# A change to a kernel

A Trainium2 kernel in raw Bass. Each change is traced through the code before it is run; then its result is given, and at the end why.

## The inputs

From the reference program:

~~~python
D_MODEL = 1024
BATCH = 1
SEQ = 512
DEPTH = 2
N_HEADS = 16
HEAD_DIM = 64
A_HEADS = 8
B_HEADS = 8
MOBA_BLOCK = 256
MOBA_TOPK = 3
MOBA_Q_CHUNK = 64
IDX_HEADS = 16
IDX_DIM = 64
DSA_TOPK_MAX = 256
DSA_Q_CHUNK = 128
DILATED_PATTERNS = ((128, 1), (512, 4), (2048, 16))
REL_BUCKETS = 32
REL_MAX_DIST = 128
D_FF = 2816
CONV_WIDTH = 3
RMS_EPS = 1e-6
DEPTH_2 = 1
CTX_LEN = 256
GRID_W = 64
BRANCH_WIDTH = 512
N_BRANCH = 3
A_KV_HEADS = 2
WINDOW = 128
B_KV_HEADS = 2
C_HEADS = 4
C_DK = 128
C_DV = 128
CHUNK = 64
BLOCK = 128
CONV_W = 3
ROPE_THETA = 10000.0
AXIS_ROPE_DIM = HEAD_DIM // 2
N_MOD = 6
EPS = 1e-6
NEG_BIG = -1e30
PROJ_SIZES = (A_HEADS * HEAD_DIM, A_KV_HEADS * HEAD_DIM, A_KV_HEADS * HEAD_DIM,
              B_HEADS * HEAD_DIM, B_KV_HEADS * HEAD_DIM, B_KV_HEADS * HEAD_DIM,
              C_HEADS * C_DK, C_HEADS * C_DK, C_HEADS * C_DK, C_HEADS * C_DV, C_HEADS * C_DV,
              N_BRANCH * D_MODEL)
PROJ_WIDTH = sum(PROJ_SIZES)
def setup_inputs(seed=0):
    out = dict(first_inputs(seed))
    for name, value in second_inputs(seed + 1).items():
        if name != "x":
            out[name + "_2"] = value
    return out
def setup_inputs(seed=0):
    import zlib
    import numpy as np
    out = dict(_drawn_inputs(seed))
    spreads = {}
    factors = {'idx_k_norm': 4.696,
     'attn_norm': 2.96,
     'final_norm': 2.809,
     'ctx_2': 4.4,
     'b_mod_2': 2.826,
     'norm_mix_2': 7.284,
     'norm_ffn_2': 9.971,
     'sink_a_2': 8.0,
     'qn_b_2': 8.0,
     'kn_b_2': 8.0,
     'gn_c_2': 8.0,
     'b_dw_2': 23.633}
    for name, (base, spread) in spreads.items():
        noise = np.random.default_rng([zlib.crc32(name.encode()), seed]).standard_normal(out[name].shape)
        drawn = base * np.exp(spread * noise) if base else spread * noise
        out[name] = jnp.asarray(drawn.astype(out[name].dtype))
    for name, factor in factors.items():
        out[name] = (out[name] * factor).astype(out[name].dtype)
    return out
~~~

## The kernel

This version passes the check below. Parts that the changes do not touch are left out, as marked.

~~~python
import math
from contextlib import ExitStack
import numpy as np
import concourse.bass as bass
from concourse import mybir
F = mybir.dt.float32
R = mybir.dt.float32r
U8 = mybir.dt.uint8
ALU = mybir.AluOpType
ACT = mybir.ActivationFunctionType
AX = mybir.AxisListType
S = 512
D = 1024
KD = 8
DFF = 2816
HALF = 11
CTX = 256
EPS = 1e-6
BIG = 1e30
# ... lines 20 to 23 left out
N_SLOT = HALF * 128
SM = {}
# ... lines 26 to 32 left out
CN = {}
# ... lines 34 to 70 left out
class Queue:
    def __init__(self, sem):
        self.sem, self.n, self.items = sem, 0, []
    def put(self, fn, *waits, inc=1):
        self.items.append((flat(waits), fn, self.sem, inc))
        self.n += inc
        return (self.sem, self.n)
    def dma(self, fn, slot, *waits):
        slot[1] += 16
        self.items.append((flat(waits), fn, slot[0], 16))
        return (slot[0], slot[1])
    def run(self, eng):
        seen = {}
        for waits, fn, sem, inc in self.items:
# ... lines 85 to 89 left out
            if inc:
                ins.then_inc(sem, inc)
def flat(x):
    out = []
    for y in x:
        if y is None:
            continue
        if isinstance(y, list):
            out += flat(y)
        else:
            out.append(y)
    return out
# ... lines 102 to 105 left out
def build_in(nc, t, out, ctx, dbg, stop):
    def sem(name):
        return ctx.enter_context(nc.semaphore(name))
    PE, V, A, P, SP = (Queue(sem(f"s_{x}")) for x in ("pe", "dve", "act", "pool", "sp"))
    base0 = (nc.sbuf_base + 63) // 64 * 64
    top = [base0]
    def sb(name, shape, dt=F, at=None):
        n = int(np.prod(shape[1:])) * (1 if dt == U8 else 4)
        n = (n + 63) // 64 * 64
        if at is None:
            off = top[0]
            top[0] += n
        else:
            off = at
        assert off + n <= nc.sbuf_usable_end, (name, off + n)
        return nc.alloc_sbuf_tensor_at(name, list(shape), dt, offset=off)
    ps = [ctx.enter_context(nc.psum_tensor(f"ps{i}", [128, 1024], F)) for i in range(4)]
    bank = [ps[i // 2][:, (i % 2) * 512:(i % 2) * 512 + 512] for i in range(8)]
    free = [[] for _ in range(8)]
    def slot(name):
        return [sem(name), 0]
    XT = sb("XT", [128, KD, S])
    hH = sb("hH", [128, KD, S], R)
    hL = sb("hL", [128, KD, S], R)
    NR, NH = 3, 3
# ... lines 131 to 134 left out
    tails = [ring_at + i * N_SLOT * 4 + 4096 for i in range(NR + 2 * NH)]
# ... lines 136 to 139 left out
    sc1 = sb("sc1", [128, 64])
    mark0 = top[0]
    def C(name, a=0, b=None):
        lo, hi = CN[name]
        return cn[:, lo + a:(hi if b is None else lo + b)]
    def M(name, a=0, b=None):
        lo, hi = SM[name]
        return sm[:, lo + a:(hi if b is None else lo + b)]
    ident = C("ident")
    d_cn, d_sm, d_x, d_misc = slot("d_cn"), slot("d_sm"), slot("d_x"), slot("d_misc")
    t_sm = SP.dma(lambda e: e.dma_start(sm[:], t["smalls"]), d_sm)
    t_x = SP.dma(lambda e: e.dma_start(XT[:], t["xT"]), d_x)
    t_cn = SP.dma(lambda e: e.dma_start(cn[:], t["consts"]), d_cn)
# ... lines 153 to 161 left out
    def advance():
        while True:
            n = U["load"]
            if n < len(units) and (n < NR or (n - NR) in raw_free):
                kt, nc_ = size(n)
                name, i = units[n]
                dst = rawb[n % NR][:, :kt * nc_]
                src = t[name][i]
# ... lines 170 to 174 left out
            if n < U["load"] and n < U["take"] + 4:
                if U["hs"] < U["rel"] + NH:
                    k = U["hs"] % NH
                    kt, nc_ = size(n)
                    r, H, L = rawb[n % NR][:, :kt * nc_], wHb[k][:, :kt * nc_], wLb[k][:, :kt * nc_]
# ... lines 180 to 202 left out
    def mm(o, l, r, start, stop, *w, inc=0):
        return PE.put(lambda e: e.matmul(o, l, r, start=start, stop=stop), *w, inc=inc)
    def gemm_cols(name, i, parts, *w):
        n, H, L, tok = take(name, i)
        kt = size(n)[0]
        last = None
        for xH, xL, o, xt in parts:
            for k in range(kt):
                mm(o, H[:, k, :], xH(k), k == 0, False, tok, xt[k], *w)
                mm(o, H[:, k, :], xL(k), False, False)
                last = mm(o, L[:, k, :], xH(k), False, k == kt - 1, inc=int(k == kt - 1))
        release(n, last)
        return last
    def gemm_rows16(name, i, parts, *w):
        n, H, L, tok = take(name, i)
        last = None
        for xH, xL, o in parts:
            for k in range(KD):
                mm(o, xH(k), H[:, k, :], k == 0, False, tok, *w)
                mm(o, xH(k), L[:, k, :], False, False)
                last = mm(o, xL(k), H[:, k, :], False, k == KD - 1, inc=int(k == KD - 1))
        release(n, last)
        return last
    def copy(q, o, i, *w, scale=1.0):
        if q is A:
            return A.put(lambda e: e.activation(o, i, ACT.Copy, scale=scale), *w)
        if scale == 1.0:
            return q.put(lambda e: e.tensor_copy(o, i), *w)
        return q.put(lambda e: e.tensor_scalar(o, i, scale, None, ALU.mult), *w)
    def act(o, i, f, *w, **kw):
        return A.put(lambda e: e.activation(o, i, f, **kw), *w)
    def tt(q, o, a, b, op, *w):
        return q.put(lambda e: e.tensor_tensor(o, a, b, op), *w)
    def stt(o, a, s, b, op0, op1, *w):
        return V.put(lambda e: e.scalar_tensor_tensor(o, a, s, b, op0, op1), *w)
    def ts(q, o, a, s1, s2, op0, op1, *w):
        if s2 is None:
            return q.put(lambda e: e.tensor_scalar(o, a, s1, None, op0), *w)
        return q.put(lambda e: e.tensor_scalar(o, a, s1, s2, op0, op1), *w)
# ... lines 242 to 250 left out
    mn = sb("mn", [128, 16, 4])
    den = sb("den", [128, 16, 4])
# ... lines 253 to 257 left out
        return act(o, o, ACT.Exp, a, scale=-0.5), a
    def sumsq(x, n, ones, b, ready):
        a = act(sq[0][:, :n], x, ACT.Square, ready, sq_free[0])
        last = mm(bank[b][:, :n], ones, sq[0][:, :n], True, True, a, t_cn, free[b], inc=1)
# ... lines 262 to 273 left out
    def norm_scale(n, b=7):
        last = mm(bank[b][:, :n], C("ones"), ssum[:, :n], True, True, ss["tok"], t_cn, free[b], inc=1)
        ss["free"] = [last]
        r, a = rsqrt_of(rs[:, :n], bank[b][:, :n], D, last, rs_free[0])
        free[b] = [a]
        return r
    def norm_split(src, n, ready, gain, dH, dL, d_free, shift=None, gtok=None):
        r = norm_scale(n)
        toks = []
        for k in range(KD):
# ... lines 284 to 293 left out
            toks.append([c, d])
            rs_free[0] = [a]
        return toks
# ... lines 297 to 303 left out
    mm(bank[0][0:32, :], rel[:], oh[:, 0:512], True, True, ta, tb)
    a = mm(bank[1][0:32, 0:TOEP - 512], rel[:], oh[:, 512:TOEP], True, True, inc=1)
    a1 = tt(V, mrow[:, 0:512], bank[0][0:32, :], mrow[:, 0:512], ALU.add, a, tc)
    a2 = tt(V, mrow[:, 512:TOEP], bank[1][0:32, 0:TOEP - 512], mrow[:, 512:TOEP], ALU.add, a)
    free[0], free[1] = [a1], [a2]
    t_toep = SP.dma(lambda e: e.dma_start(t["toep"], mrow[:]), d_rel[3], a1, a2)
    advance()
    def toep_src(h):
        return bass.AP(t["toep"].tensor, h * TOEP, [[1, 128], [1, 512]])
    top[0] = mark1
    tm = [sb(f"tm{i}", [128, S]) for i in range(2)]
# ... lines 315 to 425 stand in the diff
        return x.rearrange("p (i n) -> p i n", n=128)[:, :, ::-1]
    def hk(z):
        return lambda k: z[:, k, :]
    xready = {k: [t_x] for k in range(KD)}
    h_done = [[]]
    for k in range(KD):
        add_square(XT[:, k, :], k, t_x)
    def add_x(m, b, tok, scale=None, w=None, square=True):
        if scale is None:
            a = tt(V, XT[:, m, :], bank[b], XT[:, m, :], ALU.add, tok, xready[m])
        else:
            a = stt(XT[:, m, :], bank[b], scale, XT[:, m, :], ALU.mult, ALU.add, tok, xready[m], w)
        free[b] = [a]
# ... lines 439 to 442 left out
    def pe_done():
        return (PE.sem, PE.n)
    dslots = {}
    def debug(name, ap, *w):
        if name in dbg:
            dslots[name] = slot("dbg_" + name)
            tk = SP.dma(lambda e: e.dma_start(dbg[name], ap), dslots[name], *w)
            SP.items.append(([tk], lambda e: None, None, 0))
            return tk
    def xdbg(name):
        tk = debug(name, XT[:], [xready[m] for m in range(8)])
# ... lines 454 to 462 left out
    def mod_unit():
# ... lines 464 to 469 left out
        W_, tok = mbuf[u % 4], m_tok.pop(u)
# ... lines 471 to 491 left out
    def mod_flush():
        flush_later()
        lo, hi = mod_state.get("from", 0), mod_state["n"]
# ... lines 495 to 503 left out
    top[0] = mark1
# ... lines 505 to 513 left out
    def ffn(layer, up, down, gain, taps, cw, cb, spare, start, shift=None, gtok=None, scale=None):
# ... lines 515 to 525 left out
        def conv(b, n, dst, tok, fr):
            off0, j0 = taps[0]
            assert off0 == 0
            a = act(dst, bank[b], ACT.Identity, tok, fr, t_sm, scale=M(cw, j0 * 44 + n, j0 * 44 + n + 1),
                    bias=M(cb, n, n + 1))
            for off, j in taps[1:]:
                w_ = M(cw, j * 44 + n, j * 44 + n + 1)
# ... lines 533 to 538 left out
        for half in range(2):
            g_tok = []
            for j in range(HALF):
# ... lines 542 to 549 left out
                s_ = act(sg[z][:], cg_[z][:], ACT.Silu, ag, ffn_free["sg"][z])
                ffn_free["cg"][z] = [s_]
                p_ = tt(P, sg[z][:], sg[z][:], cv[z][:], ALU.mult, s_, av)
# ... lines 553 to 556 left out
                g_tok.append([gh, gl])
                if spare:
                    while mod_state["loaded"] < min(end, mod_state["n"] + 4):
                        mod_load(mod_state["loaded"])
                    for _ in range(2 if j == 0 else 1):
                        mod_unit()
            h_done[0] = [pe_done()]
            for m in range(8):
                b = 4 + m % 3
                tk = gemm_cols(down, half * 8 + m, [(hk(gH), hk(gL), bank[b], g_tok)], free[b])
                add_x(m, b, tk, None if scale is None else scale(m), gtok, half == 1)
# ... lines 568 to 570 left out
        return [tk, ffn_free["sg"][0], ffn_free["sg"][1], [xready[m] for m in range(8)]]
    TAPS1 = ((0, 2), (1, 1), (2, 0))
    TAPS2 = ((0, 1), (1, 0), (-1, 2))
    def attn_load_bias(h, slot_i, row, need):
        return SP.dma(lambda e: e.dma_start(tm[slot_i][:], toep_src(row)), d_tm[slot_i], t_toep, need)
    top[0] = mark2
# ... lines 577 to 590 stand in the diff
                    gtok=t_sm)
    tk = gemm_cols("we", 0, [(hk(hH), hk(hL), bank[0], hw)], free[0])
    c0 = copy(V, kiT[:], bank[0], tk)
    free[0] = [c0]
    a = sumsq(kiT[:], S, C("blk"), 6, [c0])
    r, a = rsqrt_of(rs[:], bank[6], 64, a, rs_free[0])
    free[6] = [a]
    t_ki = stt(kiT[:], kiT[:], M("idxk"), rs[:], ALU.mult, ALU.mult, r, c0)
    rs_free[0] = [t_ki]
    tk = gemm_rows16("wi", 0, [(lambda k, i=i: hH[:, k, i * 128:i * 128 + 128], lambda k, i=i: hL[:, k, i * 128:i * 128 + 128],
                              bank[1][:, i * 16:i * 16 + 16]) for i in range(4)], hw, free[1])
    w64 = wiR[:].rearrange("p a b -> p (a b)")
    a = ts(V, w64, bank[1][:, 0:64], 0.25, None, ALU.mult, None, tk)
    free[1] = [a]
    tk = mm(bank[1][:, 0:64], C("anti"), w64, True, True, a, t_cn, free[1], inc=1)
    t_wi = copy(V, w64, bank[1][:, 0:64], tk)
    free[1] = [t_wi]
    t_qi = []
    for c in range(8):
        b = c % 4
        tk = gemm_cols("we", 1 + c, [(hk(hH), hk(hL), bank[b], hw)], free[b])
        a = copy((V, A)[c % 2], turned(qiT[:, c, :]), in_blocks(bank[b]), tk)
        free[b] = [a]
        t_qi.append(a)
# ... lines 615 to 617 left out
    for i in range(1, 4):
        W = 128 * (i + 1)
        prev = None
        for h in range(16):
            b, z = 4 + n % 3, n % 2
            p0 = 64 * (h % 2)
            tk = mm(bank[b][:, :W], qiT[p0:p0 + 64, h // 2, i * 128:i * 128 + 128], kiT[p0:p0 + 64, :W], True, True,
                    t_ki, t_qi[h // 2], free[b], inc=1)
            a = act(rl[z][:, :W], bank[b][:, :W], ACT.Relu, tk, sc_free[z], scale=0.125)
            free[b] = [a]
            w_ = wiR[:, i, h:h + 1]
            if h == 0:
                prev = ts(V, sco[i][:], rl[z][:, :W], w_, None, ALU.mult, None, a, t_wi)
            else:
                prev = stt(sco[i][:], rl[z][:, :W], w_, sco[i][:], ALU.mult, ALU.add, a, prev, t_wi)
            sc_free[z] = [prev]
# ... lines 634 to 640 stand in the diff
            src = sco[i]
            prev = t_sco[i]
            for r_ in range(KEEP // 8):
                a = V.put(lambda e, i=i: e.max(m8[:], sco[i][:]), prev)
                prev = V.put(lambda e, i=i: e.match_replace(sco[i][:], m8[:], sco[i][:], LOW), a)
                if r_ % 4 == 3:
                    yield None
            t_sco[i] = ts(V, sco[i][:], sco[i][:], -2e38, BIG, ALU.is_gt, ALU.mult, prev)
            yield None
    def v_unit(name, c, b, dst, key, *w):
        tk = gemm_cols(name, c, [(hk(hH), hk(hL), bank[b], hw)], free[b])
        j = c % 2
        a = copy(A, sq[j][:], bank[b], tk, sq_free[j])
        free[b] = [a]
        flush_later()
        def turn():
            z = 4 + j
            for i in range(4):
                x = PE.put(lambda e, o=bank[z][:, i * 128:i * 128 + 128], i_=sq[j][:, i * 128:i * 128 + 128]:
                           e.transpose(o, i_, ident), a, t_cn, free[z], inc=int(i == 3))
# ... lines 661 to 665 left out
    t_qk = {}
    for c in range(24):
# ... lines 668 to 670 left out
        if kind < 2:
            tk = gemm_cols("we", 9 + c, [(hk(hH), hk(hL), bank[b], hw)], free[b])
            flush_later()
            dst = (qT, kT)[kind][:, g * 4 + cc, :]
            a = copy(A, turned(dst) if kind == 0 else in_blocks(dst), in_blocks(bank[b]), tk,
                     scale=(-0.125, 1.0)[kind])
# ... lines 677 to 683 left out
    for _ in tki:
        pass
    h_done[0] = [pe_done()]
    def run_attn(heads, row0, masked):
        tmt = {}
        st = {"n": 0}
# ... lines 690 to 697 left out
        def qk(h, i):
            p0 = 64 * (h % 2)
            c = h // 2
            W = 128 * (i + 1)
            tok = [t_qk[(c // 4, 0, c % 4)], t_qk[(c // 4, 1, c % 4)]]
            return [(qT[p0:p0 + 64, c, i * 128:i * 128 + 128], kT[p0:p0 + 64, c, :W], 0, W, tok)]
        def bias(h, i):
            k, tok = tmt[h]
            bap = tm[k][:, 384 - 128 * i:512]
            if masked and i > 0:
                z = i % 2
                W = 128 * (i + 1)
                a = tt(P, bz[z][:, :W], bap, sco[i][:], ALU.add, tok, t_sco[i], bz_free[z])
                st["bz"] = (z, a)
                return bz[z][:, :W], [a]
            st["bz"] = None
            return bap, [tok]
        def fill(h, i, m):
            if st["bz"] is not None:
                bz_free[st["bz"][0]] = [m]
            if i == 3:
                k, _ = tmt[h]
                tm_free[k] = [m, st["bz"][1]] if st["bz"] else [m]
# ... lines 721 to 740 stand in the diff
            add_x(m, b, tk)
        h_done[0] = [tk]
        return tk
    tk = mix_out("wo0")
    start = [tk, t_mix]
    if stop > 1:
        fin = ffn(0, "up0", "dn0", att_gain("ffn0"), TAPS1, "cw0", "cb0", True, start)
    xdbg("x1")
    if stop > 2:
        hw = norm_split(lambda k: XT[:, k, :], S, lambda k: xready[k], att_gain("attn1"), hk(hH), hk(hL), h_done[0])
        for c in range(24):
            b = c % 4
            kind, cc = c // 8, c % 8
            if kind < 2:
                tk = gemm_cols("wq1", c, [(hk(hH), hk(hL), bank[b], hw)], free[b])
                dst = (qT, kT)[kind][:, cc, :]
                a = copy(A, turned(dst) if kind == 0 else in_blocks(dst), in_blocks(bank[b]), tk, fin,
                         scale=(-0.125, 1.0)[kind])
                free[b] = [a]
                t_qk[(cc // 4, kind, cc % 4)] = a
            else:
                v_unit("wq1", c, b, vR[:, :, cc * 128:cc * 128 + 128], (cc // 4, kind, cc % 4), fin)
# ... lines 763 to 779 stand in the diff
            a = stt(XT[:, k, :], XT[:, k, :], M("final", k, k + 1), rs[:], ALU.mult, ALU.mult, r, xready[k])
            xready[k] = [a]
            add_square(XT[:, k, :], k, a)
        rs_free[0] = [a]
        tmod = mod_state["tok"]
        gm = sc1[:, 8:16]
        gc = sc1[:, 16:24]
        gf = sc1[:, 24:32]
        g1 = stt(gm, modT[:, 8:16, 0], 1.0, M("mix2"), ALU.add, ALU.mult, tmod, t_sm)
        g2 = stt(gc, modT[:, 8:16, 1], 1.0, M("mix2"), ALU.add, ALU.mult, tmod, t_sm)
        g3 = stt(gf, modT[:, 32:40, 0], 1.0, M("ffn2"), ALU.add, ALU.mult, tmod, t_sm)
        qn8 = ts(V, sc1[:, 32:33], M("qn"), -0.125, None, ALU.mult, None, t_sm)
        nsk = ts(V, sc1[:, 40:48], M("sink"), -1.0, None, ALU.mult, None, t_sm)
        smalls2 = [g1, g2, g3, qn8, nsk]
        f0 = fence()
        join(f0, V, A, P, PE)
# ... lines 796 to 823 stand in the diff
            add_square(ctxT[:, k, :], k, t_ctx)
        hc = norm_split(lambda k: ctxT[:, k, :], CTX, lambda k: [t_ctx], lambda k: gc[:, k:k + 1], hk(hcH),
                        hk(hcL), None, shift=lambda k: modT[:, k, 1:2], gtok=smalls2)
        hboth = [hw, hc]
        hcl = [hc[k] for k in range(KD)]
        def both(b0, b1):
            return [(hk(hH), hk(hL), bank[b0], hw), (hk(hcH), hk(hcL), bank[b1][:, :CTX], hcl)]
        def b128(b, c):
            return bank[b][:, c * 128:c * 128 + 128]
        def b3(x, n):
            return x.rearrange("p (i d) -> p i d", i=n)
        def head_norm(x, n, gain, w, b=7):
            a = sumsq(x, n, C("blk"), b, w)
            r, a1 = rsqrt_of(rs[:, :n], bank[b][:, :n], 64, a, rs_free[0])
            free[b] = [a1]
            a = stt(x, x, gain, rs[:, :n], ALU.mult, ALU.mult, r, w)
            rs_free[0] = [a]
# ... lines 841 to 851 stand in the diff
        def rope(dst, x, w):
            b = 4 + rope_n[0] % 2
            j = rope_n[0] % 2
            rope_n[0] += 1
            a = mm(bank[b], C("rot"), x, True, True, w, t_cn, free[b], inc=1)
            u = tt(V, hf[j][:], bank[b], ropes[:, 1, :], ALU.mult, a, t_rope, hf_free[j])
            free[b] = [u]
            c = tt(P, dst, x, ropes[:, 0, :], ALU.mult, w, t_rope)
            d = tt(P, dst, dst, hf[j][:], ALU.add, c, u)
            hf_free[j] = [d]
            return a, d
        t_k2, t_v2, t_q2 = {}, {}, {}
        for g, (kT2, vR2, uk, uv) in enumerate(((akT, avR, 4, 5), (bkT, bvR, 10, 11))):
            tk = gemm_cols("win", uk, both(0, 1), free[0], free[1])
            a = copy(A, qtmp[g], bank[0], tk, qt_free[g])
            c = copy(A, kT2[:, S:], bank[1][:, :CTX], tk)
            free[0], free[1] = [a], [c]
            if g == 1:
                a = head_norm(qtmp[g], S, M("kn"), [a])
                c = head_norm(kT2[:, S:], CTX, M("kn"), [c])
            x1, x2 = rope(kT2[:, 0:S], qtmp[g], [a])
            qt_free[g] = [x1, x2]
            t_k2[g] = [x2, c]
            tk = gemm_cols("win", uv, both(2, 3), free[2], free[3])
# ... lines 876 to 882 stand in the diff
                tk = gemm_cols("win", (0, 6)[g] + c, [(hk(hH), hk(hL), bank[b], hw)], free[b])
                a = copy(A, qtmp[j], bank[b], tk, qt_free[j], scale=(-0.125, 1.0)[g])
                free[b] = [a]
                if g == 1:
                    a = head_norm(qtmp[j], S, sc1[:, 32:33], [a, qn8])
                x1, x2 = rope((aqT, bqT)[g][:, c, :], qtmp[j], [a])
# ... lines 889 to 895 stand in the diff
            g, h = h // 8, h % 8
            p0 = 64 * (h // 4)
            q = (aqT, bqT)[g][p0:p0 + 64, h % 4, i * 128:i * 128 + 128]
            k = (akT, bkT)[g][p0:p0 + 64, :]
            tok = [t_q2[(g, h % 4)], t_k2[g]]
            if g == 1:
                return [(q, k[:, 0:512], 0, 512, tok), (q, k[:, 512:768], 512, 256, tok)]
            lo, hi = local(i)
            out_ = [(q, k[:, 512:768], 0, 256, tok), (q, k[:, lo * 128:lo * 128 + 256], 256, 256, tok)]
            if hi - lo == 2:
                out_.append((q, k[:, hi * 128:hi * 128 + 128], 512, 128, tok))
            return out_
        def bias2(h, i):
            if h >= 8:
                return None
# ... lines 911 to 933 stand in the diff
        decR = sb("decR", [128, 2, 1024], R)
        uR = sb("uR", [128, 2, 128], R, at=tails[0])
        lmask = [sb(f"lmask{i}", [128, 8 - i, 128], U8, at=tails[1 + i]) for i in range(2)]
        zc = [sb(f"zc{i}", [128, 768]) for i in range(2)]
        vc = sb("vc", [128, 768])
# ... lines 939 to 942 left out
        vr = sb("vr", [128, 6, 128])
        qts = [sb(f"qt{i}", [128, S]) for i in range(2)]
        E4 = sb("E4", [128, 4, 4, 128])
        Z = [in_blocks(ssum[:, :]), in_blocks(hf[1][:, :])]
        scT = in_blocks(hf[0][:, :])
        qa = [in_blocks(sq[i][:, :]) for i in range(2)]
        st8 = [sb(f"st{i}", [128, 3, 128], at=tails[3 + i]) for i in range(3)]
        def state(d, c):
            n_ = 4 * d + c
            return st8[n_ // 3][:, n_ % 3, :]
        def mask(n_):
            return lmask[n_ // 8][:, n_ % 8:n_ % 8 + 1, :].to_broadcast([128, 4, 128])
# ... lines 955 to 967 left out
        z_tk, vc_tk, q_tk, s_tk = {}, {}, {}, {}
# ... lines 969 to 990 left out
        for _ in projections(0):
            pass
        lf_fr, kd_fr, kc_fr, vr_fr, qa_fr, st_fr, sc_fr2 = [], [], [[], []], [], [[], []], [[], []], []
        t6_fr, e_free, z_f = [], [t_lm], [[], []]
        sc_t = None
        for h in range(4):
            gen = projections(h + 1) if h < 3 else iter(())
            qt = in_blocks(qts[h % 2][:, :])
            v_t = None
            qa_t, st_t, kc_t = {}, {}, {}
            for d in range(2):
                zt = z_tk[(h, d)]
                x = act(t6[:], zc[d][:], ACT.Abs, zt, t6_fr)
                x = act(t6[:], t6[:], ACT.Exp, x, scale=-1.0)
                x = act(t6[:], t6[:], ACT.Ln, x, bias=1.0)
                lf_t = stt(lfc[:], zc[d][:], 0.0, t6[:], ALU.min, ALU.subtract, x, zt, lf_fr, kd_fr)
                x = tt(V, t6[:], lfc[:], zc[d][:], ALU.subtract, lf_t)
                z_fr[d] = [x]
                kc_t[d] = act(kcc[d][:], t6[:], ACT.Exp, x, kc_fr[d])
                x = V.put(lambda e: e.tensor_reduce(f6r[:], lfc[:, :].rearrange("p (c n) -> p c n", n=128), AX.X,
# ... lines 1011 to 1017 stand in the diff
                    x = PE.put(lambda e, o=o, i_=lfc[:, c * 128:c * 128 + 128]: e.transpose(o, i_, ident), lf_t,
                               free[2], free[3], inc=int(c == 5))
                lf_fr = [x]
                a1 = copy(A, lfH[:, 0:4, :], b3(bank[2], 4), x)
                a2 = copy(A, lfH[:, 4:6, :], b3(bank[3][:, :CTX], 2), x)
                b1 = tt(V, lfL[:, 0:4, :], b3(bank[2], 4), lfH[:, 0:4, :].bitcast(F), ALU.subtract, a1)
                b2 = tt(V, lfL[:, 4:6, :], b3(bank[3][:, :CTX], 2), lfH[:, 4:6, :].bitcast(F), ALU.subtract, a2)
                free[2], free[3] = [b1], [b2]
                lr_t = [a1, a2, b1, b2]
                for c in range(6):
                    o = b128(6, c) if c < 4 else b128(7, c - 4)
                    xk = PE.put(lambda e, o=o, i_=kcc[d][:, c * 128:c * 128 + 128]: e.transpose(o, i_, ident), kc_t[d],
                                free[6], free[7], inc=int(c == 5))
                next(gen, None)
                mm(bank[4], uR[:, d, :], lfH[:, 0:4, :], True, False, lr_t, free[4], t_u)
                mm(bank[4], uR[:, d, :], lfL[:, 0:4, :], False, True)
                mm(bank[5][:, :CTX], uR[:, d, :], lfH[:, 4:6, :], True, False, free[5])
                x = mm(bank[5][:, :CTX], uR[:, d, :], lfL[:, 4:6, :], False, True, inc=1)
                e1 = act(t6[:, 0:S], bank[4], ACT.Exp, x, kc_t[d])
                e2 = act(t6[:, S:768], bank[5][:, :CTX], ACT.Exp, x)
# ... lines 1038 to 1070 left out
                if d == 1:
                    zi_tok = tt(P, Z[0], in_blocks(kcc[0][:, 0:S]), in_blocks(kcc[1][:, 0:S]), ALU.add, kc_t[0],
                                kc_t[1], z_f[0])
                    for c in range(4):
                        y = mm(b128(2, c), Z[0][:, c, :], qt[:, c, :], True, True, zi_tok, q_tk[h], free[2],
                               inc=int(c == 3))
# ... lines 1077 to 1082 left out
                for grp in range(2):
# ... lines 1084 to 1086 left out
                    for m_ in range(4):
# ... lines 1088 to 1104 left out
                        for c in range(4):
                            x = mm(b128(pb, c), zz[:, c, :], zz[:, c, :], True, True, w1, w2, free[pb],
                                   inc=int(c == 3))
# ... lines 1108 to 1118 left out
            for c in range(4):
                mm(b128(2, c), vr[:, c, :], scT[:, c, :], True, False, v_t, sc_t, free[2])
                mm(b128(2, c), state(0, c), qa[0][:, c, :], False, False, st_t[0], qa_t[0])
                x = mm(b128(2, c), state(1, c), qa[1][:, c, :], False, True, st_t[1], qa_t[1], inc=1)
            vr_fr, sc_fr2 = [x], [x]
# ... lines 1124 to 1130 left out
            y = stt(rs[:], bank[2], M("gn"), rs[:], ALU.mult, ALU.mult, r, x)
            free[2] = [y]
            y = tt(P, yc[:, h, :], yc[:, h, :], rs[:], ALU.mult, y, s_tk[h])
            rs_free[0] = [y]
        tk = debug("yc", yc[:], y)
        f2 = fence()
        join(f2, V, A, P, PE)
        top[0] = mark3
        yH, yL = sb("yH", [128, 12, S], R), sb("yL", [128, 12, S], R)
        acc = [rs, sb("acc1", [128, S])]
# ... lines 1141 to 1151 stand in the diff
        n = 0
        for m in range(8):
            j = m % 2
            for br in range(3):
                z = n % 2
                n += 1
                tk = gemm_cols("win", 32 + 8 * br + m, [(hk(hH), hk(hL), bank[z], hw)], free[z])
                g_ = act(gt[z][:], bank[z], ACT.Sigmoid, tk, gt_f[z])
                free[z] = [g_]
                tk = gemm_cols("wbr", 8 * br + m, [(lambda k, br=br: yH[:, 4 * br + k, :],
                                                    lambda k, br=br: yL[:, 4 * br + k, :], bank[2 + z],
                                                    ty[4 * br:4 * br + 4])], free[2 + z])
                if br == 0:
                    a = tt(V, acc[j][:], bank[2 + z], gt[z][:], ALU.mult, tk, g_, acc_f[j])
                    free[2 + z], gt_f[z] = [a], [a]
                    prev = a
                else:
                    a = tt(V, tmp[z][:], bank[2 + z], gt[z][:], ALU.mult, tk, g_, tmp_f[z])
                    free[2 + z], gt_f[z] = [a], [a]
                    prev = tt(P, acc[j][:], acc[j][:], tmp[z][:], ALU.add, a, prev)
# ... lines 1172 to 1177 left out
        h_done[0] = [tk]
# ... lines 1179 to 1195 left out
        tk = SP.dma(lambda e, k=k: e.dma_start(out[:, k, :], XT[:, k, :]), d_out, a)
# ... lines 1197 to 1201 left out
    def _(e):
        SP.run(e)
    @blk.tensor
    def _(e):
        PE.run(e)
    @blk.vector
    def _(e):
        V.run(e)
    @blk.scalar
    def _(e):
        A.run(e)
    @blk.gpsimd
    def _(e):
# ... lines 1215 to 1217 left out
    def put(name, v):
        c[:, CN[name][0]:CN[name][1]] = v
# ... lines 1220 to 1269 left out
def pack(w, kt=None):
    K, N = w.shape
    return np.ascontiguousarray(w.reshape(K // 128, 128, N // 128, 128).transpose(2, 1, 0, 3)).reshape(
        N // 128, 128, K)
def cols(v):
    return v.reshape(-1, 128).T
def lay(i):
# ... lines 1277 to 1279 left out
    def put(name, v):
        sm[:, SM[name][0]:SM[name][1]] = v
# ... lines 1282 to 1297 left out
    put("sink", np.broadcast_to(g["sink_a_2"].reshape(1, 8), (128, 8)))
# ... lines 1299 to 1302 left out
    o["ctxT"] = np.ascontiguousarray(g["ctx_2"][0].T.reshape(8, 128, CTX).transpose(1, 0, 2))
    o["rel"] = np.concatenate([g["rel_bias"], g["rel_bias"]], 1)
    we = g["w_in_even"][0]
    o["we"] = np.concatenate([pack(np.concatenate([we[:, 4096:4160], we[:, 4096:4160]], 1)), pack(we[:, 3072:4096]),
                              pack(we[:, :3072])], 0)
    o["wi"] = np.ascontiguousarray(we[:, 4160:4176].reshape(8, 128, 16).transpose(1, 0, 2)).reshape(1, 128, 128)
    o["wq1"] = pack(g["w_in_odd"][0])
    for l in range(2):
        o[f"wo{l}"] = pack(g["w_o"][l])
        o[f"up{l}"] = pack(g["w_up"][l])
        o[f"dn{l}"] = np.concatenate([pack(g["w_down"][l][:1408]), pack(g["w_down"][l][1408:])], 0)
    o["wmod"] = pack(g["w_mod_2"][0])
    wi = g["w_in_2"][0]
# ... lines 1316 to 1322 stand in the diff
    return o
def kernel(**inputs):
    import concourse.bacc as _bacc
    from concourse.bass_utils import run_bass_kernel_spmd as _run
    nc = _bacc.Bacc("TRN2", target_bir_lowering=False, num_devices=1)
    arrays = lay(inputs)
    t = {k: nc.dram_tensor(f"in_{k}", v.shape, mybir.dt.from_np(v.dtype), kind="ExternalInput").ap()
         for k, v in arrays.items()}
    t["toep"] = nc.dram_tensor("toep", (32, TOEP), F, kind="Internal").ap()
    out = nc.dram_tensor("out_y", (128, KD, S), F, kind="ExternalOutput").ap()
    build(nc, t, out)
    r = _run(nc, [{f"in_{k}": v for k, v in arrays.items()}], core_ids=[0])
    y = r.results[0]["out_y"]
    return np.ascontiguousarray(y.transpose(2, 1, 0)).reshape(1, S, D)
~~~

## The check

Each version is built for the chip and then run in the instruction-level simulator with its race detector on. The run must end, and the outputs must be finite and agree with the reference within bounds. A version can fail by a data race, a semaphore race, a deadlock, NaN or inf, wrong values, a read of memory that it has not written, or a refusal by the build. The simulator fills memory that was never written with NaN and refuses most reads of bytes that still belong to an earlier tile.

## Change 1, to the kernel above

~~~diff
--- before.py
+++ after.py
@@ -315,111 +315,121 @@
     d_tm = [slot(f"d_tm{i}") for i in range(2)]
     Sp = [sb(f"Sp{i}", [128, S]) for i in range(2)]
     Pr = [sb(f"Pr{i}", [128, S]) for i in range(2)]
-    PT = [sb(f"PT{i}", [128, S]) for i in range(2)]
-    Sp_free, Pr_free, PT_free = [[], []], [[], []], [[], []]
+    Pr.append(sb("Pr2", [128, S]))
+    PT_at = top[0]
+    PT = [sb(f"PT{i}", [128, 4, S]) for i in range(2)]
+    Sp_free, Pr_free, PT_free = [[], []], [[], [], []], [[], []]
     tm_free = [[], []]
-    stat_free = [[]]
     mark2 = top[0]
-    def attention(items, width2, qk, bias, vblk, init, finish, sink=None, fill=None):
+    def fence():
+        return [(q.sem, q.n) for q in (PE, V, A, P)]
+    def join(f, *qs):
+        for q in qs:
+            q.items.append((flat([f]), lambda e: None, None, 0))
+    def attention(items, wide, lead, qk, bias, slots, vpair, init, finish, fill=None):
         st = {}
         n = len(items)
-        for step in range(n + 2):
+        pend = []
+        heads = -1
+        for step in range(n + 4):
+            for f_ in pend:
+                f_()
+            pend = []
             if step < n:
-                h, i, nb = items[step]
-                W = nb * 128
+                h, i = items[step]
+                W = 128 * len(slots(h, i))
                 sbk = step % 2
                 S_ps = ps[sbk]
                 fr = free[2 * sbk] + free[2 * sbk + 1]
                 last = None
                 for lhsT, rhs, col, w_, tok in qk(h, i):
                     last = mm(S_ps[:, col:col + w_], lhsT, rhs, True, True, tok, fr, inc=1)
-                j = step % 2
+                j, jp = step % 2, step % 3
                 bi = bias(h, i)
                 mcol = mn[:, h:h + 1, i]
                 ini = init(h)
                 if bi is None:
-                    assert isinstance(ini, float)
-                    m = V.put(lambda e, o=mcol, x=S_ps[:, :W]: e.tensor_reduce(o, x, AX.X, ALU.min), last,
-                              stat_free[0])
-                    src, sfree = S_ps[:, :W], True
+                    m = V.put(lambda e, o=mcol, x=S_ps[:, :W]: e.tensor_reduce(o, x, AX.X, ALU.min), last)
+                    src = S_ps[:, :W]
                 else:
                     bap, btok = bi
-                    m = V.put(lambda e, o=Sp[j][:, :W], x=S_ps[:, :W], y=bap, c=mcol, ini=ini:
+                    if lead:
+                        copy(V, Sp[j][:, 0:1], ini, Sp_free[j])
+                    m = V.put(lambda e, o=Sp[j][:, lead:lead + W], x=S_ps[:, :W], y=bap, c=mcol, ini=ini:
                               e.tensor_tensor_reduce(o, x, y, 1.0, ini, ALU.add, ALU.min, c),
-                              last, btok, Sp_free[j], stat_free[0])
-                    src, sfree = Sp[j][:, :W], False
+                              last, btok, Sp_free[j])
+                    src = Sp[j][:, :lead + W]
                     free[2 * sbk] = free[2 * sbk + 1] = [m]
-                x = act(Pr[j][:, :W], src, ACT.Exp, m, Pr_free[j], stat_free[0], scale=-1.0, bias=mcol,
+                x = act(Pr[jp][:, :lead + W], src, ACT.Exp, m, Pr_free[jp], scale=-1.0, bias=mcol,
                         accum_out=den[:, h:h + 1, i])
-                if sfree:
+                if bi is None:
                     free[2 * sbk] = free[2 * sbk + 1] = [x]
                 else:
                     Sp_free[j] = [x]
                 if fill is not None:
                     fill(h, i, m)
-                st[step] = dict(x=x, m=m)
+                st[step] = dict(x=x)
             if 1 <= step <= n:
-                q = step - 1
-                h, i, nb = items[q]
-                j = q % 2
-                if width2:
+                h, i = items[step - 1]
+                W = 128 * len(slots(h, i))
+                p_ = Pr[(step - 1) % 3][:, lead:lead + W]
+                dcol = den[:, h:h + 1, i]
+                a = V.put(lambda e, d_=dcol: e.reciprocal(d_, d_), st[step - 1]["x"])
+                st[step - 1]["p"] = ts(V, p_, p_, dcol, None, ALU.mult, None, a)
+            if step >= 3 and step - 3 < n and items[step - 3][1] == 3:
+                h = items[step - 3][0]
+                heads += 1
+                ob = 6 + heads % 2
+                z = heads % len(PT)
+                cover = {}
+                for i in range(4):
+                    for b in slots(h, i):
+                        cover.setdefault(b, []).append(i)
+                order = sorted(cover, key=lambda b: -len(cover[b]))
+                assert len(cover[order[0]]) == 4
+                for b in order:
+                    lo, hi = 128 * cover[b][0], 128 * cover[b][-1] + 128
+                    vap, vtok = vpair(h, b)
+                    last = mm(bank[ob][:, lo:hi], vap, PT[z][:, b, lo:hi], b == order[0], b == order[-1],
+                              st["pt"], vtok, free[ob], inc=int(b == order[-1]))
+                PT_free[z] = [last]
+                st["pt"] = []
+                free[ob], then = finish(h, ob, last)
+                pend.append(then)
+            if 2 <= step <= n + 1:
+                q = step - 2
+                h, i = items[q]
+                j, jp = q % 2, q % 3
+                z = (heads + 1) % len(PT)
+                if wide:
                     T_ps, tb_ = ps[2], [4, 5]
                 else:
                     T_ps, tb_ = ps[2][:, 512 * j:512 * j + 512], [4 + j]
-                last = None
-                for b in range(nb):
-                    last = PE.put(lambda e, o=T_ps[:, b * 128:b * 128 + 128], x=Pr[j][:, b * 128:b * 128 + 128]:
-                                  e.transpose(o, x, ident), st[q]["x"], t_cn, [free[z] for z in tb_],
-                                  inc=int(b == nb - 1))
-                Pr_free[j] = [last]
-                eq = (V, A)[q % 2]
-                c = copy(eq, PT[j][:, :nb * 128], T_ps[:, :nb * 128], last, PT_free[j])
-                for z in tb_:
-                    free[z] = [c]
-                st[q]["pt"] = c
-            if step >= 2:
-                q = step - 2
-                h, i, nb = items[q]
-                j = q % 2
-                ob = 6 + h % 2
-                last = None
-                for b in range(nb):
-                    vap, vtok = vblk(h, i, b)
-                    last = mm(bank[ob][:, i * 64:i * 64 + 64], PT[j][:, b * 128:b * 128 + 128], vap, b == 0,
-                              b == nb - 1, st[q]["pt"], vtok, free[ob] if i == 0 else None, inc=int(b == nb - 1))
-                PT_free[j] = [last]
-                if i == 3:
-                    ds = []
-                    if sink is not None:
-                        s_ = sink(h)
-                        a = ts(V, sc1[:, 0:4], mn[:, h, :], s_, None, ALU.add, None, st[q]["m"], t_sm, sink_free[0])
-                        a = act(sc1[:, 4:8], sc1[:, 0:4], ACT.Exp, a)
-                        a = tt(V, den[:, h, :], den[:, h, :], sc1[:, 4:8], ALU.add, a, st[q]["x"])
-                        sink_free[0] = [a]
-                        ds = [a]
-                    a = V.put(lambda e, x=den[:, h, :]: e.reciprocal(x, x), st[q]["x"], ds)
-                    o3 = bank[ob][:, 0:256].rearrange("p (i d) -> p i d", i=4)
-                    dd = den[:, h:h + 1, :].rearrange("p a i -> p i a").to_broadcast([128, 4, 64])
-                    a = tt(V, finish(h), o3, dd, ALU.mult, a, last)
-                    free[ob] = [a]
-                    st["done"] = a
-        stat_free[0] = [st["done"]]
-        return st["done"]
-    sink_free = [[]]
-    def rows_to_cols(src, nchunk, dH, dL, ready, d_free, rows=None):
-        toks = []
-        for c in range(nchunk):
-            b = c % 4
-            last = None
-            for i in range(4):
-                last = PE.put(lambda e, o=bank[b][:, i * 128:i * 128 + 128], x=src(i, c): e.transpose(o, x, ident),
-                              ready, t_cn, free[b], inc=int(i == 3))
-            x = (rows or in_blocks)(bank[b])
-            a = copy(A, in_blocks(dH(c)), x, last, d_free)
-            d = tt(V, in_blocks(dL(c)), x, in_blocks(dH(c)).bitcast(F), ALU.subtract, a, d_free)
-            free[b] = [d]
-            toks.append([a, d])
-        return toks
+                bs = slots(h, i)
+                for n_ in range(len(bs)):
+                    c_ = n_ * 128
+                    last = PE.put(lambda e, o=T_ps[:, c_:c_ + 128], x=Pr[jp][:, lead + c_:lead + c_ + 128]:
+                                  e.transpose(o, x, ident), st[q]["p"], t_cn, [free[y] for y in tb_],
+                                  inc=int(n_ == len(bs) - 1))
+                Pr_free[jp] = [last]
+                runs = []
+                for n_, b in enumerate(bs):
+                    if runs and b == runs[-1][1] + runs[-1][2]:
+                        runs[-1][2] += 1
+                    else:
+                        runs.append([n_, b, 1])
+                cs_ = []
+                for n_, b, w_ in runs:
+                    eq = (A, V)[q % 2]
+                    cs_.append(copy(eq, PT[z][:, b:b + w_, i * 128:i * 128 + 128],
+                                    T_ps[:, n_ * 128:(n_ + w_) * 128].rearrange("p (b n) -> p b n", n=128), last,
+                                    PT_free[z]))
+                for y in tb_:
+                    free[y] = list(cs_)
+                st["pt"] = st.get("pt", []) + cs_
+        for f_ in pend:
+            f_()
+        return fence()
     def in_blocks(x):
         return x.rearrange("p (i n) -> p i n", n=128)
     def turned(x):
@@ -577,14 +587,13 @@
     qT = sb("qT", [128, 8, S])
     kT = sb("kT", [128, 8, S])
     vR = sb("vR", [128, 4, D])
-    mixed = sb("mixed", [128, 4, D])
-    kiT = PT[0]
+    kiT = Pr[2]
     wiR = sb("wiR", [128, 4, 16])
     sco = [None] + [sb(f"sco{i}", [128, 128 * (i + 1)]) for i in range(1, 4)]
     m8 = sb("m8", [128, 8])
     rl = Pr
     bz = sq
-    qiT = mixed[:, :, :].rearrange("p a b -> p (a b)").rearrange("p (c n) -> p c n", c=8)
+    qiT = sb("qiT", [128, 8, S], at=PT_at)
     def att_gain(name):
         return lambda k: M(name, k, k + 1)
     hw = norm_split(lambda k: XT[:, k, :], S, lambda k: xready[k], att_gain("attn0"), hk(hH), hk(hL), None,
@@ -634,7 +643,6 @@
             n += 1
         prev = tt(V, sco[i][:, W - 128:W], sco[i][:, W - 128:W], C("causal"), ALU.add, prev, t_cn)
         t_sco[i] = prev
-    qi_free = [tk]
     topk_prog = []
     def topk_steps():
         for i in range(1, 4):
@@ -721,20 +729,27 @@
                 later = [x for x in heads if x not in tmt]
                 if later:
                     need(later[0])
-        def vblk(h, i, b):
+        def vpair(h, b):
             c = h // 2
-            return vR[:, b, h * 64:h * 64 + 64], [t_qk[(c // 4, 2, c % 4)]]
-        return attention([(h, i, i + 1) for h in heads for i in range(4)], False, qk, bias, vblk, lambda h: BIG,
-                         lambda h: mixed[:, :, h * 64:h * 64 + 64], fill=fill)
+            return vR[:, b, c * 128:c * 128 + 128], [t_qk[(c // 4, 2, c % 4)]]
+        def finish(h, ob, tok):
+            p0, c = 64 * (h % 2), h // 2
+            x = turned(bank[ob][p0:p0 + 64, :])
+            H, L = in_blocks(hH[p0:p0 + 64, c, :]), in_blocks(hL[p0:p0 + 64, c, :])
+            a = copy(A, H, x, tok, h_done[0])
+            free_ = []
+            def low():
+                d = tt(V, L, x, H.bitcast(F), ALU.subtract, a, h_done[0])
+                free_.append(d)
+                mt[c] += [a, d]
+            return free_, low
+        return attention([(h, i) for h in heads for i in range(4)], False, 0, qk, bias,
+                         lambda h, i: list(range(i + 1)), vpair, lambda h: BIG, finish, fill)
     bz_free = sq_free
-    free[6] = free[6] + qi_free
-    free[7] = free[7] + qi_free
-    V.put(lambda e: e.memset(sc1[:, 60:61], 0.0), qi_free)
+    mt = [[] for _ in range(8)]
     t_mix = run_attn(list(range(8)), 0, False)
     t_mix = run_attn(list(range(8, 16)), 0, True)
-    debug("mixed0", mixed[:], t_mix)
     def mix_out(wo):
-        mt = rows_to_cols(lambda i, c: mixed[:, i, c * 128:c * 128 + 128], 8, hk(hH), hk(hL), t_mix, h_done[0], turned)
         for m in range(8):
             b = 4 + m % 3
             tk = gemm_cols(wo, m, [(hk(hH), hk(hL), bank[b], mt)], free[b])
@@ -763,17 +778,12 @@
         flush_later()
         h_done[0] = [pe_done()]
         for f_ in (tm_free, Sp_free, Pr_free, PT_free):
-            f_[0], f_[1] = f_[0] + flat([fin]), f_[1] + flat([fin])
-        stat_free[0] = stat_free[0] + flat([fin])
+            f_[:] = [y + flat([fin]) for y in f_]
+        mt = [[] for _ in range(8)]
         t_mix = run_attn(list(range(16)), 16, False)
         tk = mix_out("wo1")
         fin = ffn(1, "up1", "dn1", att_gain("ffn1"), TAPS1, "cw1", "cb1", True, [tk, t_mix])
         xdbg("x2")
-    def fence():
-        return [(q.sem, q.n) for q in (PE, V, A, P)]
-    def join(f, *qs):
-        for q in qs:
-            q.items.append((flat([f]), lambda e: None, None, 0))
     if stop > 3:
         r = norm_scale(S)
         for k in range(KD):
@@ -796,28 +806,29 @@
         top[0] = mark1
         hcH = sb("hcH", [128, KD, CTX], R)
         hcL = sb("hcL", [128, KD, CTX], R)
-        mixed2 = sb("mixed2", [128, 4, D])
+        mixed2 = sb("mixed2", [128, 8, S])
         yc_at = top[0]
         yc = sb("yc", [128, 4, S])
         mark3 = top[0]
-        Sp = [sb(f"Sq{i}", [128, 768]) for i in range(2)]
-        Pr = [sb(f"Pq{i}", [128, 768]) for i in range(2)]
-        PT = [sb(f"PU{i}", [128, 768]) for i in range(2)]
+        Sp = [sb(f"Sq{i}", [128, 641]) for i in range(2)]
+        Pr = [sb(f"Pq{i}", [128, 768]) for i in range(3)]
+        PT = [sb("PU", [128, 6, S])]
         aqT = sb("aqT", [128, 4, S])
         bqT = sb("bqT", [128, 4, S])
         akT, bkT = sb("akT", [128, 768], at=yc_at), sb("bkT", [128, 768])
-        avR, bvR = sb("avR", [128, 6, 128]), sb("bvR", [128, 6, 128])
+        avR, bvR = [[sb(f"{x}{i}", [128, 3, 128], at=tails[2 * (x == "bvR") + i]) for i in range(2)]
+                    for x in ("avR", "bvR")]
         ropes = sb("ropes", [128, 2, S], at=yc_at + 3072)
         band = sb("band", [128, 1152])
         d_b2 = [slot(f"d_b2{i}") for i in range(5)]
         ctxT = mixed2[:, :, :].rearrange("p a b -> p (a b)")[:, 0:2048].rearrange("p (k n) -> p k n", k=8)
-        qtmp = [mixed2[:, 2, 0:512], mixed2[:, 2, 512:1024]]
+        qtmp = [mixed2[:, 4, :], mixed2[:, 5, :]]
         qt_free = [[], []]
         t_ctx = SP.dma(lambda e: e.dma_start(ctxT, t["ctxT"]), d_b2[0], f0)
         t_rope = SP.dma(lambda e: e.dma_start(ropes[:], t["ropes"]), d_b2[1], f0)
         t_band = SP.dma(lambda e: e.dma_start(band[:], t["band"]), d_b2[2], f0)
         for z in (Sp_free, Pr_free, PT_free):
-            z[0], z[1] = [], []
+            z[:] = [[] for _ in z]
         hw = norm_split(lambda k: XT[:, k, :], S, lambda k: xready[k], lambda k: gm[:, k:k + 1], hk(hH), hk(hL),
                         h_done[0], shift=lambda k: modT[:, k, 0:1], gtok=smalls2)
         for k in range(KD):
@@ -841,11 +852,11 @@
             return a
         def turn6(dst, src, b0, b1, *w):
             for c in range(6):
-                o = b128(b0, c) if c < 4 else b128(b1, c - 4)
+                o = b128((b0, b1)[c // 3], c % 3)
                 x = PE.put(lambda e, o=o, i_=src[:, c * 128:c * 128 + 128]: e.transpose(o, i_, ident), list(w), t_cn,
                            free[b0], free[b1], inc=int(c == 5))
-            a = copy(V, dst[:, 0:4, :], b3(bank[b0], 4), x)
-            c = copy(V, dst[:, 4:6, :], b3(bank[b1][:, :CTX], 2), x)
+            a = copy(V, dst[0], b3(bank[b0][:, 0:384], 3), x)
+            c = copy(V, dst[1], b3(bank[b1][:, 0:384], 3), x)
             free[b0], free[b1] = [a], [c]
             return [a, c]
         rope_n = [0]
@@ -876,7 +887,7 @@
             a = copy(A, Pr[g][:, 0:S], bank[2], tk)
             c = copy(A, Pr[g][:, S:768], bank[3][:, :CTX], tk)
             free[2], free[3] = [a], [c]
-            t_v2[g] = turn6(vR2, Pr[g], 4, 5, a, c)
+            t_v2[g] = turn6([y[:, :, :] for y in vR2], Pr[g], 4, 5, a, c)
         for g in range(2):
             for c in range(4):
                 b, j = c % 4, c % 2
@@ -889,7 +900,7 @@
                 qt_free[j] = [x1, x2]
                 t_q2[(g, c)] = x2
         mixed_ready = [qt_free[0], qt_free[1], hc]
-        join(mixed_ready, V)
+        join(mixed_ready, V, A)
         def local(i):
             return max(i - 1, 0), min(i + 1, 3)
         def qk2(h, i):
@@ -911,23 +922,23 @@
             lo, hi = local(i)
             n_ = 256 + 128 * (hi - lo + 1)
             return (band[:, 640:640 + n_] if i == 0 else band[:, 0:n_]), [t_band]
-        def vblk2(h, i, b):
-            g, h = h // 8, h % 8
-            if g == 0:
-                blk_ = 4 + b if b < 2 else local(i)[0] + b - 2
-            else:
-                blk_ = b
-            return (avR, bvR)[g][:, blk_, 64 * (h // 4):64 * (h // 4) + 64], [t_v2[g]]
-        def nb2(h, i):
+        def slots2(h, i):
             lo, hi = local(i)
-            return 6 if h >= 8 else 2 + hi - lo + 1
-        sink_free[0] = []
-        tA = attention([(h, i, nb2(h, i)) for h in range(8) for i in range(4)], True, qk2, bias2, vblk2,
-                       lambda h: sc1[:, 40 + h:41 + h], lambda h: mixed2[:, :, h * 64:h * 64 + 64],
-                       sink=lambda h: M("sink", h, h + 1))
-        tB = attention([(h, i, 6) for h in range(8, 16) for i in range(4)], True, qk2, bias2, vblk2,
-                       lambda h: BIG, lambda h: mixed2[:, :, h * 64:h * 64 + 64])
-        tk = debug("yab", mixed2[:], tA, tB)
+            return list(range(6)) if h >= 8 else [0, 1] + [2 + b for b in range(lo, hi + 1)]
+        def vpair2(h, b):
+            g = h // 8
+            blk_ = b if g else (4 + b if b < 2 else b - 2)
+            return (avR, bvR)[g][blk_ // 3][:, blk_ % 3, :], [t_v2[g]]
+        t_mx = {}
+        def finish2(h, ob, tok):
+            p0 = 64 * (h % 8 // 4)
+            a = copy((V, A)[h % 2], mixed2[p0:p0 + 64, 4 * (h // 8) + h % 4, :], bank[ob][p0:p0 + 64, :], tok)
+            return [a], lambda: None
+        attention([(h, i) for h in range(8) for i in range(4)], True, 1, qk2, bias2, slots2, vpair2,
+                  lambda h: sc1[:, 40 + h:41 + h], finish2)
+        t_mx = attention([(h, i) for h in range(8, 16) for i in range(4)], True, 0, qk2, bias2, slots2, vpair2,
+                         lambda h: BIG, finish2)
+        tk = debug("yab", mixed2[:], t_mx)
         f1 = fence()
         join(f1, V, A, P, PE)
         top[0] = mark3
@@ -1011,7 +1022,7 @@
                                                     ALU.add), lf_t)
                 f6_t = act(f6[:, d, :], f6r[:], ACT.Exp, x, st_fr[d])
                 if d == 0:
-                    v_t = turn6(vr, vc, 6, 7, vc_tk[h], vr_fr)
+                    v_t = turn6([vr[:, 0:3, :], vr[:, 3:6, :]], vc, 6, 7, vc_tk[h], vr_fr)
                     vc_fr[0] = v_t
                 for c in range(6):
                     o = b128(2, c) if c < 4 else b128(3, c - 4)
@@ -1141,11 +1152,11 @@
         gt, tmp = sq, hf
         top[0] = mark1
         mH, mL = sb("mH", [128, KD, S], R), sb("mL", [128, KD, S], R)
-        ty = rows_to_cols(lambda i, c: mixed2[:, i, c * 128:c * 128 + 128], 8, hk(yH), hk(yL), [tA, tB], None)
-        join(pe_done(), V, A, P)
-        for c in range(4):
-            a = copy(A, yH[:, 8 + c, :], yc[:, c, :])
-            b = tt(P, yL[:, 8 + c, :], yc[:, c, :], yH[:, 8 + c, :].bitcast(F), ALU.subtract, a)
+        ty = []
+        for c in range(12):
+            src = mixed2[:, c, :] if c < 8 else yc[:, c - 8, :]
+            a = copy(A, yH[:, c, :], src)
+            b = tt((V, P)[c % 2], yL[:, c, :], src, yH[:, c, :].bitcast(F), ALU.subtract, a)
             ty.append([a, b])
         acc_f, gt_f, tmp_f = [rs_free[0], []], sq_free, hf_free
         tm_ = []
@@ -1316,7 +1327,8 @@
     perm = np.concatenate([np.arange(h * 64, h * 64 + 64) for c in range(4) for h in (c, c + 4)])
     aq, bq = wi[:, :512][:, perm], wi[:, 768:1280][:, perm]
     o["win"] = pack(np.concatenate([aq, wi[:, 512:768], bq, wi[:, 1280:]], 1))
-    o["wbr"] = np.concatenate([pack(g["w_branch_2"][0, n]) for n in range(3)], 0)
+    wb = g["w_branch_2"][0]
+    o["wbr"] = np.concatenate([pack(wb[0][perm]), pack(wb[1][perm]), pack(wb[2])], 0)
     o["wout"] = pack(g["w_out_2"][0])
     o["up2"] = pack(g["w_up_2"][0])
     o["dn2"] = np.concatenate([pack(g["w_down_2"][0][:1408]), pack(g["w_down_2"][0][1408:])], 0)
~~~

### Trace

1. The hunks in order.
 - Attention core: third `Pr`; `PT` becomes `[128,4,S]` x2; `stat_free` goes. P is normalised before the transpose, and one PV group per head goes into bank 6/7. `fence`/`join` move up.
 - Layer buffers: `mixed` goes, `kiT = Pr[2]`, `qiT` sits at `PT_at`.
 - The `qi_free` waits and the `sc1[:,60:61]` memset go.
 - `finish` writes `hH`/`hL` directly, with `mt` as tokens.
 - Layer 1 adds `fin` to every free list.
 - Second model: `mixed2` `[128,8,S]`, `Sp` 641 wide, three `Pq`, one `PU`, `avR`/`bvR` in `tails[0..3]`, `turn6` split 3+3, plus `slots2`, `vpair2` and `finish2`.
 - The `yH`/`yL` copy loop replaces `rows_to_cols` and `join(pe_done(), V, A, P)`. `wbr` rows are permuted.

2. Ring indices. Item 0: QK and Exp at step 0, reciprocal and scale at step 1, transposes into `PT[0]` at step 2 (heads=-1, z=0). Item 3 is transposed at step 5. Step 6 does PV first (heads=0, z=0, bank 6), then transposes item 4 with z=1. With one `PU`, z stays 0, but `PT_free[0]=[last]` is set just before item 4's copy, which waits on it. The last PV comes at step n+2, inside `range(n + 4)`, and its `then` runs at n+3.

3. Can `Pr` be overwritten early? Exp of item 3 writes `Pr[0]` at step 3; `Pr_free[0]` was set by item 0's transposes at step 2. The transposes wait on `st[q]["p"]`, and that op waits on the reciprocal, which waits on Exp. At every step each wait points to something queued earlier, so no cycle forms.

4. PV accumulation. Causal: block 0 covers i=0..3, so the start matmul writes all 512 columns; block 1 writes 128:512, block 3 writes 384:512. The Trainium skill's PSUM page says `first_mm` clears the bank's bits and later matmuls add where bits are set. All columns are set by the first, so the sums are right. For heads A, blocks 0 and 1 cover all four. Block 2 covers i=0,1; 3 covers 0,1,2; 4 covers 1,2,3; 5 covers 2,3. Every `lo:hi` is contiguous and was written by that head's copies.

5. Slot mapping. A, i=2: slots `[0,1,3,4,5]`, W=640, runs (0,0,2) and (2,3,3). QK places context at 0:256, blocks 1,2 at 256:512, block 3 at 512:640, and `vpair2` gives 4,5,1,2,3. B uses identity order, with context at 4,5. These agree.

6. The sink column. `Sp[:,0:1]` gets -sink, the reduce starts from the same value, and Exp over 641 columns gives a denominator that includes exp(sink-max). `Sp` holds exactly 641. Exp waits on `m`, whose count on the V semaphore exceeds the copy's, so the copy has completed. Transposes skip the column through `lead`.

7. Output layout. Layers 0/1: V pair `c` yields features on 128 partitions, and head h owns `64*(h%2)`, matching `hH[p0:p0+64,c,:]`. Queries were turned on writing `qT`, and `turned(bank...)` undoes that. In the second model, the pairing (c, c+4) puts head h at chunk h%4, half h//4. `wb[0][perm]` uses the same `perm`.

8. Is `hH` overwritten while gemms read it? `h_done[0] = [pe_done()]` precedes both layers' attention, and both writes carry it. In `low`, V reads the PSUM bank only after A's token `a`. `free_` is filled before the bank returns two heads later. Both operands and output use the same partitions, and only A and V touch PSUM.

9. Aliases. `qiT` is 16384 bytes, exactly both `PT` tiles. The first `PT` copy waits on a PE count above every index matmul. `kiT` in `Pr[2]` is overwritten at step 2, after `m` waited on a later PE count. This replaces the removed `qi_free`. The removed memset wrote a column no printed line reads.

10. Does dropping `stat_free` expose `mn`/`den`? V's reciprocal waits on the Exp that reads `mn`, so V's later rewrite follows. A's later `den` write waits on a newer V `m`. Both are ordered.

11. `mixed2` regions. `ctxT` fills chunks 0..3 and `qtmp` is 4 and 5. `finish2` writes from V and A, and `join(mixed_ready, V, A)` now covers both.

12. Tails. A tail is 5632-4096=1536 bytes, and `[128,3,128]` fp32 is 1536. Units in this phase have kt 8 or 4, so they stop at 4096 bytes. The f0 join precedes, so dn1's use is over. Later `uR`, `lmask` and `st8` take the same tails. The writes of `uR`/`lmask` are in left-out lines, behind the printed `join(f1, V, A, P, PE)`; their neighbours at mark3 already overlap attention buffers.

13. The removed `join(pe_done(), V, A, P)`: `mH`+`mL` from mark1 are 32768 bytes, so `mL` lands on `mixed2`. Is `mL` chunk 0 written before `mixed2` is read? Its write follows the acc chain through br=2. The PE gemms there wait on `ty[8:12]` and earlier on `ty[0:8]`, so all twelve A copies and V/P subtractions have completed. `yc` lies beyond `mL`. Closed.

14. Space past mark3: 5248+9216+12288+16384+3072+4608=50816 bytes for attention. The later `yH`,`yL`,`acc1` take 51200, so the peak does not rise there. In layer 0 the total falls by 2048.

15. `turn6` 3+3: banks b0/b1 hold 384 columns each, and both callers pass matching halves. In layer 1, `f_[:] = [...]` covers the third `Pr`; in the second model `z[:] = [[] for _ in z]` resets all three. `t_mix` is now a fence, stronger than before.

16. No printed line leads to a fault. The riskiest new access is `mL` over `mixed2` without the join, closed by the `ty[4 * br:4 * br + 4]` waits; second is `uR` on the tail holding `avR`, closed by `join(f1, V, A, P, PE)`. The forecast is a pass.

Verdict before the run: it passes the check (chance of passing: 82 in 100).

### Result

The version passed the check.

## Why change 1 passed

A near version failed with a data race:

~~~text
PsumBankConflict: PSUM bank conflict (core 0): Activation READ(ps2) and the earlier DVE READ(ps2) both use PSUM bank 4, partitions 0-31, and nothing orders them: the earlier instruction is DVE instruction #1839 and engine Activation is only synchronized with DVE instructions through #1836.
Prior Instruction I-16950 : DVE TensorCopy wait:S[s_pe]>=672 out=[dt.float32@PU_121_set+1792:[[3072, 128], [512, 3], [1, 128]]] in=[dt.float32@ps2_set+256:[[1024, 128], [1, 384]]]  update:S[s_dve]++1
[cut]
~~~

From that version to this one:

~~~diff
--- before.py
+++ after.py
@@ -420,6 +420,6 @@
                         runs.append([n_, b, 1])
                 cs_ = []
-                for k_, (n_, b, w_) in enumerate(runs):
-                    eq = (A, V)[(q + k_) % 2]
+                for n_, b, w_ in runs:
+                    eq = (A, V)[q % 2]
                     cs_.append(copy(eq, PT[z][:, b:b + w_, i * 128:i * 128 + 128],
                                     T_ps[:, n_ * 128:(n_ + w_) * 128].rearrange("p (b n) -> p b n", n=128), last,
~~~

The easiest break lies in the `PT` copies. `slots2` leaves a gap for heads 0 to 7. At i=2 the slots are `[0,1,3,4,5]`, so the runs read `ps2` columns 0:256 and 256:640. At i=3 they are `[0,1,4,5]`, read as 0:256 and 256:512. Both runs touch bank 4, and each copy waits only on the same `last` and `PT_free[z]`.

Here `eq = (A, V)[q % 2]` puts both copies of an item on one queue, so two engines never share the bank. Between items the order comes from `free[y] = list(cs_)`: the next transposes wait for these copies, and the next copies wait for those transposes.

The near version used `(A, V)[(q + k_) % 2]`, which splits an item over both engines. The printed DVE copy fits i=2, second run: input `ps2_set+256`, 384 columns; output `PU_121_set+1792` = 3*512+256. The Activation read is likely the same item's first run; the message does not print its columns.

The deciding rule is in the message and in the Trainium skill's PSUM page: two engines on one bank and quadrant need an order, even read against read and at disjoint columns. The near version on a chip is not run; that page measured wrong data and error 1004 for overlapping reads.

The trace in hindsight. The forecast was right, but no step decided the place the near version exposes. Step 5 listed "runs (0,0,2) and (2,3,3)" and never asked which engines read bank 4 for them. Step 16 named `mL` over `mixed2` as the riskiest access instead.

Recounted: 50816 and 51200 bytes, the 1536-byte tails, the 641 columns and the 16384-byte alias all hold.

For `uR` and `lmask` step 12 has the printed `join(f1, V, A, P, PE)`; the pass settles in the simulator that those are ordered. The pass also supports the closures in steps 9 and 13 for `qiT`, `kiT` and the dropped join.

To carry over. When one PSUM tile is evacuated by several copies, list each copy's banks and engine for the items with a gap in their blocks. Such copies on disjoint columns of one bank and quadrant still need one queue or a wait, reads included.
